# A change to a kernel

A Trainium2 kernel in raw Bass. Each change is traced through the code before it is run; then its result is given, and at the end why.

## The inputs

From the reference program:

~~~python
D_MODEL = 1024
BATCH = 1
SEQ = 512
DEPTH = 1
HEAD_DIM = 64
N_HEADS_A = 8
N_KV_A = 2
N_HEADS_B = 8
N_KV_B = 2
WIDTH_A = N_HEADS_A * HEAD_DIM
WIDTH_B = N_HEADS_B * HEAD_DIM
MIX_WIDTH = WIDTH_A + WIDTH_B
Q_BLOCK = 128
WINDOW = 128
GRID_W = 64
ROPE_THETA = 10000.0
EPS = 1e-6
D_FF = ((8 * D_MODEL + 3 * 256 - 1) // (3 * 256)) * 256
IN_COLS = (N_HEADS_A + 2 * N_KV_A + N_HEADS_B + 2 * N_KV_B) * HEAD_DIM
SPLITS = tuple(int(s) for s in np.cumsum([WIDTH_A, N_KV_A * HEAD_DIM, N_KV_A * HEAD_DIM,
                                           WIDTH_B, N_KV_B * HEAD_DIM])[:])
PLE_DIM = 256
D_POOL = D_MODEL // 2
POOL_WINDOWS = (2, 4, 8, 16)
N_POOL_GROUPS = len(POOL_WINDOWS)
POOL_GROUP_DIM = D_POOL // N_POOL_GROUPS
SB_HEADS = 8
SB_HEAD_DIM = 64
D_SB = SB_HEADS * SB_HEAD_DIM
D_FF_2 = ((8 * D_MODEL // 3 + 255) // 256) * 256
D_IN = D_POOL + 3 * D_SB + 2 * D_MODEL
RMS_EPS = 1e-6
_drawn_inputs = setup_inputs
def setup_inputs(seed=0):
    out = dict(first_inputs(seed))
    for name, value in second_inputs(seed + 1).items():
        if name != "x":
            out[name + "_2"] = value
    return out
def setup_inputs(seed=0):
    import zlib
    import numpy as np
    out = dict(_drawn_inputs(seed))
    spreads = {}
    factors = {'sink_b': 8.0,
     'norm_mix_2': 7.882,
     'pool_scale_2': 8.0,
     'norm_ffn_2': 19.236,
     'norm_ple_2': 64.0,
     'norm_final_2': 7.431,
     'p_2': 3.765,
     'w_ple_gate_2': 5.641,
     'w_ple_proj_2': 3.772}
    for name, (base, spread) in spreads.items():
        noise = np.random.default_rng([zlib.crc32(name.encode()), seed]).standard_normal(out[name].shape)
        drawn = base * np.exp(spread * noise) if base else spread * noise
        out[name] = __import__('jax').numpy.asarray(drawn.astype(out[name].dtype))
    for name, factor in factors.items():
        out[name] = (out[name] * factor).astype(out[name].dtype)
    return out
~~~

## The kernel

This version passes the check below. Parts that the changes do not touch are left out, as marked.

~~~python
D = 1024
S = 512
P = 128
KD = D // P
FF = 2816
KF = FF // P
HD = 64
NH = 8
NB = S // P
EPS = 1e-6
SCALE = HD ** -0.5
POOL_WINDOWS = (2, 4, 8, 16)
PADW = 16
RAW = 2048
NEG = -3.0e38
DOWN_TILES = KF // 2
UNITS_IN1, UNITS_OUT1 = 6, 4
UNITS_FF, UNITS_DOWN = 2 * (KF // 2), 2 * KD
UNITS_IN2, UNITS_POOL, UNITS_BRANCH, UNITS_OUT2 = 16, 2, 2, 4
U_IN1 = 0
U_OUT1 = U_IN1 + UNITS_IN1
U_FF1 = U_OUT1 + UNITS_OUT1
U_DOWN1 = U_FF1 + UNITS_FF
U_IN2 = U_DOWN1 + UNITS_DOWN
U_POOL = U_IN2 + UNITS_IN2
U_BRA = U_POOL + UNITS_POOL
U_BRB = U_BRA + UNITS_BRANCH
# ... lines 28 to 30 left out
U_PLEP = U_DOWN2 + UNITS_DOWN
U_PLEG = U_PLEP + 1
N_UNITS = U_PLEG + 4
NORM_A_STEP = 38
LN_EXP, SILU, SIGMOID = "natural_log_exp_and_others", "silu_and_others", "sigmoid_and_others"
GAINS = ["norm_mix_pre", "norm_mix_post", "norm_ffn_pre", "norm_ffn_post", "norm_mix_2", "norm_ffn_2",
         "norm_ple_2", "norm_final_2", "group_norm_a", "group_norm_b", "pool_scale_2"]
GAIN_W = [KD] * 8 + [4] * 3
GAIN_AT = {n: sum(GAIN_W[:i]) for i, n in enumerate(GAINS)}
G_QN = sum(GAIN_W)
G_KN = G_QN + 1
G_SINK = G_QN + 2
G_COLS = G_SINK + NH
C_ID, C_ONE, C_HONE, C_ROT, C_TRI, C_NEG1, C_SMASK = (P * i for i in range(7))
C_MASK = 7 * P
C_COSA, C_SINA, C_COSB, C_SINB = (9 * P + S * i for i in range(4))
C_INVC = 9 * P + 4 * S
C_COLS = C_INVC + 4 * PADW
ORDER1 = [4, 5, 0, 1, 2, 3, 10, 11, 6, 7, 8, 9]
V1 = [5, 11]
NORMED = [4, 0, 1, 2, 3]
ROPED = [c for c in ORDER1 if c not in V1]
ORDER2 = [*range(8, 12), *range(4, 8), *range(12, 16), *range(0, 4), *range(16, 32)]
STEPS = [(0, h, b, 0, NB) for h in range(NH) for b in range(NB)] + [
    (1, h, b, max(b - 1, 0), min(b + 2, NB)) for h in range(NH) for b in range(NB)]
def build(nc, xT, pT, weights, gains, consts, outT):
# ... lines 57 to 60 left out
    ACT = mybir.ActivationFunctionType
    ALU = mybir.AluOpType
    AX = mybir.AxisListType
    ctx = ExitStack()
    with ctx:
        def sb(name, shape, dt=f32, stack=ctx):
            return stack.enter_context(nc.sbuf_tensor(name, shape, dt))
        def sem(name):
            return ctx.enter_context(nc.semaphore(name))
        X = sb("X", [P, KD, S])
# ... lines 71 to 82 left out
            diag = sb("diag", [P, NB, P], stack=shared)
        factors_sb = sb("factors_sb", [P, S])
        stat = sb("stat", [P, 5, NB])
        with ExitStack() as lowpart:
            h_lo = sb("h_lo", [P, KD, S], f32r, lowpart)
        F = sb("F", [P, KD, S])
        h_hi = sb("h_hi", [P, KD, S], f32r)
        with ExitStack() as st:
            with ExitStack() as st2:
                F1 = sb("F1", [P, KD, S], stack=st2)
            QA = sb("QA", [P, 4, S], stack=st)
            QB = sb("QB", [P, 4, S], stack=st)
            KDA = sb("KDA", [P, 2, S], stack=st)
            KDB = sb("KDB", [P, 2, S], stack=st)
            VA = sb("VA", [P, NB, P], stack=st)
            VB = sb("VB", [P, NB, P], stack=st)
            c1 = sb("c1", [P, C_COLS], stack=st)
            with ExitStack() as st2:
                OT = sb("OT", [P, 8, S], stack=st2)
            y = sb("y", [P, 2, S], stack=st)
            ysq = sb("ysq", [P, 2, S], stack=st)
            rt = sb("rt", [P, 6, S], stack=st)
            prob = sb("prob", [P, 3, S], stack=st)
            ident_r = sb("ident_r", [P, P], f32r, st)
            mask_r = sb("mask_r", [P, 2, P], f32r, st)
            PT = sb("PT", [P, 2, NB, S], stack=st)
            nmax = sb("nmax", [P, 64], stack=st)
            den = sb("den", [P, 64], stack=st)
            rden = sb("rden", [P, 64], stack=st)
        with ExitStack() as st:
            mid_hi = sb("mid_hi", [P, KF, S], f32r, st)
            mid_lo = sb("mid_lo", [P, KF, S], f32r, st)
        with ExitStack() as st:
# ... lines 116 to 128 left out
            GA = sb("GA", [P, KD, S], stack=st)
            GB = sb("GB", [P, KD, S], stack=st)
            UP = sb("UP", [P, 4, S], stack=st)
            OB = sb("OB", [P, 4, S], stack=st)
            c2 = sb("c2", [P, 3 * P + 4 * PADW], stack=st)
        with ExitStack() as st:
            PP = sb("PP", [P, KD, S], stack=st)
            OUT = sb("OUT", [P, KD, S], stack=st)
        ps = ctx.enter_context(nc.psum_tensor("ps", [P, 8, S], f32))
        R_BANK, SS_BANK = 4, 5
        GROUP_A_BANK = 7
# ... lines 140 to 144 left out
        gain_landed, c0_landed, c1_landed, c2_landed, p_landed = (
            sem(n) for n in ("gain_landed", "c0_landed", "c1_landed", "c2_landed", "p_landed"))
        p_hi_ready, p_lo_ready = sem("p_hi_ready"), sem("p_lo_ready")
        dve_self, act_self, pool_self = sem("dve_self"), sem("act_self"), sem("pool_self")
        ysq_ready, rot_done, hsum_done, hvar_ready, hguess_ready, rope_done, v_ready = (
            sem(n) for n in ("ysq_ready", "rot_done", "hsum_done", "hvar_ready", "hguess_ready", "rope_done",
                             "v_ready"))
        vtr_done = sem("vtr_done")
        masks_ready, s_done, nmax_ready, exp_done, pn_ready, tr_done, pt_ready, av_done, ot_ready = (
            sem(n) for n in ("masks_ready", "scores_done", "negmax_ready", "exp_done", "prob_normed", "transposed",
                             "pt_ready", "av_done", "ot_ready"))
        z_done, ln_done, sp_ready, sp_masked, cum_done, a_done, av2_done, ob_ready = (
            sem(n) for n in ("z_done", "ln_done", "sp_ready", "sp_masked", "cum_done", "a_done", "av2_done", "ob_ready"))
        v2tr_done, v2_ready = sem("v2tr_done"), sem("v2_ready")
# ... lines 159 to 166 left out
            def __init__(self, sem, base=0):
                self.sem, self.base = sem, base
            def __call__(self, n):
                return self.sem, self.base + n
        NORM_EVENTS = ("squares",
# ... lines 172 to 182 left out
        class Norm:
            def __init__(self, n, kind, before):
                self.n, self.before = n, before
                self.r_bank, self.ss_bank = R_BANK, SS_BANK
                (self.squares, self.summed, self.total, self.var, self.guess, self.diag, self.factor, self.f32,
                 self.hi, self.lo) = (Count(norm_sems[e], norm_counts[e]) for e in NORM_EVENTS)
                n_f32 = {"split": n, "late": 1, "added": n, "final": 0}[kind]
                self.factor_used = self.f32(n_f32)
                for e in NORM_EVENTS:
                    norm_counts[e] += (n if e in ("squares", "summed") else n_f32 if e == "f32" else
                                       (n if kind in ("split", "late") else 0) if e in ("hi", "lo") else 1)
        norms = []
        for n, kind in ((KD, "split"), (4, "split"), (4, "split"), (KD, "added"), (KD, "late"), (KD, "added"),
                        (KD, "late"), (KD, "late"), (KD, "split"), (KD, "final")):
# ... lines 197 to 200 left out
        PHASES = [("in1", 12, "A", 4, 1), ("out1", KD, "A", 4, 1), ("ff1", 2 * KF, "D", 4, 1),
# ... lines 202 to 205 left out
        GROUP, EVAC, BEFORE, BASE = {}, {}, {}, {}
# ... lines 207 to 217 left out
        USED = []
# ... lines 219 to 226 left out
        def gcol(name, k):
            c = GAIN_AT[name] + k
            return gain[:, c:c + 1]
        def tiles_of(u):
            if U_DOWN1 <= u < U_IN2 or U_DOWN2 <= u < U_PLEP:
                return DOWN_TILES
            return 2 if U_POOL <= u < U_BRA else 16
        @block.sync
        def _(sp):
            def load(u, slot, width, first=False):
                if not first:
                    sp.wait_ge(lo_ready, u - 1)
                sp.dma_start(w_raw[slot][:, 0:width * P], weights[bass.ds(u, 1), :, 0:width * P]
                             if not isinstance(u, int) else weights[u, :, 0:width * P]
                             ).then_inc(raw_landed[slot], 16)
# ... lines 242 to 247 left out
            def run(start, n):
                with sp.Fori(0, n // 2) as i:
                    for slot in range(2):
                        u = i * 2 + (start + slot)
                        sp.wait_ge(lo_ready, u - 1)
                        sp.dma_start(w_raw[slot][:, 0:tiles_of(start) * P],
                                     weights[bass.ds(u, 1), :, 0:tiles_of(start) * P]
                                     ).then_inc(raw_landed[slot], 16)
# ... lines 256 to 269 left out
            def sum_squares(nm):
                if nm.before is not None:
                    pool.wait_ge(*nm.before.total(1))
                nc.gpsimd.memset(sqsum[:, :], 0.0).then_inc(nm.summed.sem, 1)
                for j in range(nm.n - 1):
                    pool.wait_ge(*nm.squares(j + 1))
                    pool.wait_ge(*nm.summed(j + 1))
                    nc.gpsimd.tensor_tensor(sqsum[:, :], sqsum[:, :], sq[:, j % 2, :], ALU.add
                                            ).then_inc(nm.summed.sem, 1)
            def zero_masked(t):
                for at in (0, 512, 896, 1024):
                    v = t[:, at:at + P]
                    last = nc.gpsimd.affine_select(out=v, in_=v, compare_op=ALU.is_gt, fill=0.0, base=0,
                                                   pattern=[[1, P]], channel_multiplier=-1)
                return last
# ... lines 285 to 292 left out
        def _(pe):
            def mm(out, lhsT, rhs, start=True, stop=True, loose=False):
                return nc.tensor.matmul(out, lhsT, rhs, start=start, stop=stop, skip_group_check=loose)
            def three(bank, slot, t, hi, lo, start, stop):
                whi, wlo = w_hi[slot][:, t * P:(t + 1) * P], w_lo[slot][:, t * P:(t + 1) * P]
                mm(ps[:, bank, :], whi, hi, start, False)
                mm(ps[:, bank, :], whi, lo, False, False)
                return mm(ps[:, bank, :], wlo, hi, False, stop)
            def wait_bank(phase, j):
                if BEFORE[phase, j]:
                    e, n = BEFORE[phase, j]
                    pe.wait_ge(evac_act if e == "A" else evac_dve, n)
            def group(slot, t0, ks, bank, hi, lo, start=True, stop=True, ready=None):
                for n, k in enumerate(ks):
                    if ready is not None:
                        pe.wait_ge(ready[0], ready[1] + k + 1)
                    last = three(bank, slot, t0 + n, hi[:, k, :], lo[:, k, :], start and n == 0,
                                 stop and n == len(ks) - 1)
                last.then_inc(group_done, 1)
            def first_unit(phase, u, ks, hi, lo, readies):
                for j in range(2):
                    wait_bank(phase, j)
                pe.wait_ge(lo_ready, u + 1)
                for n, (k, ready) in enumerate(zip(ks, readies)):
                    pe.wait_ge(*ready)
                    for j in range(2):
                        last = three(j, u % 2, j * len(ks) + n, hi[:, k, :], lo[:, k, :], n == 0, n == len(ks) - 1)
                        if n == len(ks) - 1:
                            last.then_inc(group_done, 1)
            def parts_of(count):
                return [count(k + 1) for k in KS]
            def unit(phase, u, j0, nchunks, ks, hi, lo, after=None):
                pe.wait_ge(lo_ready, u + 1)
                for c in range(nchunks):
                    wait_bank(phase, j0 + c)
                    group(u % 2, c * len(ks), ks, (j0 + c) % 4, hi, lo)
                    if after:
                        after(j0 + c)
            def total(nm):
                for src, ready, n in ((sqsum[:, :], nm.summed, nm.n), (sq[:, (nm.n - 1) % 2, :], nm.squares, nm.n)):
                    pe.wait_ge(*ready(n))
                    for b in range(NB):
                        last = mm(ps[:, nm.ss_bank, b:b + 1], src[:, b * P:(b + 1) * P], ones[:, 0:1],
                                  ready is nm.summed and b == 0, True, loose=True)
                last.then_inc(nm.total.sem, 1)
            def factor(nm):
                pe.wait_ge(*nm.diag(1))
                if nm.before is not None:
                    pe.wait_ge(*nm.before.factor_used)
                mm(ps[:, nm.r_bank, :], ones[:, :], diag[:, :, :]).then_inc(nm.factor.sem, 1)
            KS = range(KD)
            pe.wait_ge(c0_landed, 32)
            total(n_mix_pre)
            factor(n_mix_pre)
            def free_item(j):
                if j >= 0:
                    if ORDER1[j] in V1:
                        pe.wait_ge(v_ready, V1.index(ORDER1[j]) + 1)
                    else:
                        pe.wait_ge(rope_done, ROPED.index(ORDER1[j]) + 1)
            def item(j):
                if j < 0:
# ... lines 355 to 357 left out
                if j == 0:
                    pe.wait_ge(*n_mix_pre.lo(KD))
                    pe.wait_ge(c1_landed, 16)
                pe.wait_ge(evac_act, EVAC["in1", j][1])
                if c in V1:
                    for b in range(NB):
                        last = nc.tensor.transpose(ps[:, 4 + j % 2, b * P:(b + 1) * P],
                                                   y[:, j % 2, b * P:(b + 1) * P], ident[:, :])
                    last.then_inc(vtr_done, 1)
                    return
                mm(ps[:, 4 + j % 2, :], c1[:, C_ROT:C_ROT + P], y[:, j % 2, :]).then_inc(rot_done, 1)
                if c in NORMED:
                    pe.wait_ge(ysq_ready, NORMED.index(c) + 1)
                    mm(ps[:, 6 + j % 2, :], c1[:, C_HONE:C_HONE + P], ysq[:, j % 2, :]).then_inc(hsum_done, 1)
            first_unit("in1", 0, KS, h_hi, h_lo, parts_of(n_mix_pre.lo))
            for u in range(1, UNITS_IN1):
                unit("in1", u, 2 * u, 2, KS, h_hi, h_lo,
                     after=lambda j: (item(0) if j == 2 else None, item(j - 1)))
            item(11)
            pe.wait_ge(rope_done, len(ROPED))
            pe.wait_ge(v_ready, 2)
            pe.wait_ge(evac_act, EVAC["in1", 11][1])
            def scores(s):
                if s >= 64:
                    return
                kind, h, b, k0, k1 = STEPS[s]
                if s >= 3:
                    pe.wait_ge(exp_done, s - 2)
                q, kd = (QA, KDA) if kind == 0 else (QB, KDB)
                r, w, bank = HD * (h % 2), (k1 - k0) * P, s % 3
                last = mm(ps[:, bank, 0:w], q[r:r + HD, h // 2, b * P:(b + 1) * P],
                          kd[r:r + HD, h // 4, k0 * P:k1 * P], True, kind == 0, loose=kind == 1)
                if kind:
                    if b:
                        mm(ps[:, bank, 0:P], ident_r[:, :], mask_r[:, 0, :], False, True, loose=True)
                    if b + 1 < NB:
                        mm(ps[:, bank, w - P:w], ident_r[:, :], mask_r[:, 1, :], False, True, loose=True)
                    last = mm(ps[:, bank, w:w + 1], ident[:, :], gain[:, G_SINK + h:G_SINK + h + 1], False, True,
# ... lines 396 to 437 left out
            def ffn(phase, down, u_ff, u_down, nm, mids0):
# ... lines 439 to 442 left out
                with pe.Fori(1, KF // 2) as i:
                    for half in range(2):
                        for c in range(2):
                            pe.wait_ge(lo_ready, i * 2 + (u_ff + 1 + half))
                            pe.wait_ge(evac_dve, i * 4 + (d0 - 3 + 2 * half + c))
                            group(half, c * KD, KS, 2 * half + c, h_hi, h_lo)
                g0, a0, d0 = BASE[down]
                pe.wait_ge(evac_dve, d0)
                def chunk(j, c, ready=None):
                    for part in range(2):
                        pe.wait_ge(lo_ready, j * 2 + (u_down + part + 1))
                        group(part, 0, range(part * DOWN_TILES, (part + 1) * DOWN_TILES), c, mid_hi, mid_lo,
                              part == 0, part == 1, ready)
# ... lines 456 to 467 left out
            def vee(i):
                pe.wait_ge(evac_dve, EVAC["in2", 8 + i][1])
                if i >= 2:
                    pe.wait_ge(v2_ready, i - 1)
                for b in range(NB):
                    last = nc.tensor.transpose(ps[:, 4 + i % 2, b * P:(b + 1) * P],
                                               hf[:, i % 2, b * P:(b + 1) * P], ident[:, :])
                last.then_inc(v2tr_done, 1)
# ... lines 476 to 480 left out
            Z = ps[:, 4:7, :].rearrange("p b s -> p (b s)")
            AHEAD = 4
            def three_rows(slot, t0, bank, k0, k1):
                for k in range(k0, k1):
                    last = three(bank, slot, t0 + k, h_hi[:, k, :], h_lo[:, k, :], k == 0, k == KD - 1)
                return last
            ZAT = [0, 512, 1024, 896]
# ... lines 488 to 549 left out
        def _(act):
            n_self = [0]
            def link(ins):
                n_self[0] += 1
                ins.then_inc(act_self, 1)
                act.wait_ge(act_self, n_self[0])
            def af(out, in_, func, **kw):
                return nc.scalar.activation(out, in_, func, **kw)
            def split(u, slot=None, width=None):
                slot = u % 2 if slot is None else slot
                width = tiles_of(u) if width is None else width
                half = u // 2 if isinstance(u, int) else None
                act.wait_ge(raw_landed[slot], 16 * (half + 1))
                if u >= 2:
                    act.wait_ge(group_done, USED[u - 2])
                af(w_hi[slot][:, 0:width * P], w_raw[slot][:, 0:width * P], ACT.Copy).then_inc(hi_ready, 1)
            def square(nm, j, src):
                if j >= 2:
                    act.wait_ge(*nm.summed(j))
                af(sq[:, j % 2, :], src, ACT.Square).then_inc(nm.squares.sem, 1)
            def tables(name):
                nc.scalar.preload_act_table_set(name)
            def guess(nm):
                act.wait_ge(*nm.var(1))
                link(af(stat[:, 1, :], stat[:, 0, :], ACT.Ln))
                af(stat[:, 2, :], stat[:, 1, :], ACT.Exp, scale=-0.5).then_inc(nm.guess.sem, 1)
            def high_one(nm, dst, k, n0):
                act.wait_ge(*nm.f32(k + 1))
                af(dst[:, n0 + k, :], hf[:, k % 2, :], ACT.Copy).then_inc(nm.hi.sem, 1)
            def high(nm, dst, n0=0):
                for k in range(nm.n):
                    high_one(nm, dst, k, n0)
            def late_part(nm, name, k):
                square(nm, k, X[:, k, :])
                af(h_hi[:, k, :], X[:, k, :], ACT.Copy, scale=gcol(name, k)).then_inc(nm.hi.sem, 1)
            def late_factors(nm):
                act.wait_ge(*nm.factor(1))
                af(factors_sb[:, :], ps[:, nm.r_bank, :], ACT.Copy).then_inc(nm.f32.sem, 1)
            tables(LN_EXP)
            act.dma_start(gain[:, :], gains[:, :]).then_inc(gain_landed, 16)
            act.dma_start(ident[:, :], consts[:, C_ID:C_ID + P]).then_inc(c0_landed, 16)
            act.dma_start(ones[:, :], consts[:, C_ONE:C_ONE + P]).then_inc(c0_landed, 16)
            act.dma_start(hf[:, :, :], pT.rearrange("(k p) s -> p k s", p=P)).then_inc(p_landed, 16)
            act.dma_start(c1[:, :], consts[:, :]).then_inc(c1_landed, 16)
            act.wait_ge(gain_landed, 16)
            for k in range(KD):
                act.wait_ge(x_landed[k // 2], 16)
                square(n_mix_pre, k, X[:, k, :])
            act.wait_ge(p_landed, 16)
            af(p_hi[:, :, :], hf[:, :, :], ACT.Copy).then_inc(p_hi_ready, 1)
            guess(n_mix_pre)
            split(0)
            split(1)
            high(n_mix_pre, h_hi)
            def free_item(j):
                if j >= 0:
                    if ORDER1[j] in V1:
                        act.wait_ge(v_ready, V1.index(ORDER1[j]) + 1)
                    else:
                        act.wait_ge(rope_done, ROPED.index(ORDER1[j]) + 1)
            def finish(j):
                c = ORDER1[j]
                if c in V1:
                    act.wait_ge(vtr_done, V1.index(c) + 1)
                    af((VA if c == 5 else VB)[:, :, :], ps[:, 4 + j % 2, :].rearrange("p (b c) -> p b c", b=NB),
                       ACT.Copy).then_inc(v_ready, 1)
                elif c in NORMED:
                    act.wait_ge(hvar_ready, NORMED.index(c) + 1)
                    link(af(rt[:, 4, :], rt[:, 3, :], ACT.Ln))
                    af(rt[:, 4, :], rt[:, 4, :], ACT.Exp, scale=-0.5).then_inc(hguess_ready, 1)
            for j in range(12):
                c = ORDER1[j]
                act.wait_ge(group_done, GROUP["in1", j])
                free_item(j - 2)
                if c in NORMED:
                    af(ysq[:, j % 2, :], ps[:, j % 4, :], ACT.Square).then_inc(ysq_ready, 1)
                    g = gain[:, G_KN:G_KN + 1] if c == 4 else gain[:, G_QN:G_QN + 1]
                    af(y[:, j % 2, :], ps[:, j % 4, :], ACT.Copy, scale=g).then_inc(evac_act, 1)
                else:
                    af(y[:, j % 2, :], ps[:, j % 4, :], ACT.Copy).then_inc(evac_act, 1)
                if j % 2:
                    split(j // 2 + 2)
                if j:
                    finish(j - 1)
            finish(11)
            def copy_pt(s):
                kind, h, b, k0, k1 = STEPS[s]
                g = s // 4
                act.wait_ge(tr_done, s + 1)
                if g >= 2 and s % 4 == 0:
                    act.wait_ge(av_done, g - 1)
                n = k1 - k0
                af(PT[:, g % 2, k0:k1, b * P:(b + 1) * P],
                   ps[:, 3 + s % 2, 0:n * P].rearrange("p (b c) -> p b c", b=n), ACT.Copy).then_inc(pt_ready, 1)
            def copy_out(c):
                act.wait_ge(av_done, 2 * c + 2)
                af(OT[:, c, :], ps[:, 5 + c % 2, :], ACT.Copy).then_inc(ot_ready, 1)
            def square_group(nm, c0, j):
                act.wait_ge(ot_ready, c0 + j + 1)
                square(nm, j, OT[:, c0 + j, :])
            af(ident_r[:, :], ident[:, :], ACT.Copy).then_inc(masks_ready, 1)
            af(mask_r[:, :, :], c1[:, C_MASK:C_MASK + 2 * P].rearrange("p (m c) -> p m c", m=2), ACT.Copy
               ).then_inc(masks_ready, 1)
            for s, (kind, h, b, k0, k1) in enumerate(STEPS):
                w = (k1 - k0) * P + kind
                act.wait_ge(nmax_ready, s + 1)
                if s >= 3:
                    act.wait_ge(tr_done, s - 2)
# ... lines 658 to 677 left out
            for j in range(KD):
                act.wait_ge(group_done, GROUP["out1", j])
                square(n_mix_post, j, ps[:, j % 4, :])
                af(F1[:, j, :], ps[:, j % 4, :], ACT.Copy).then_inc(evac_act, 1)
                if j % 2:
                    split(U_OUT1 + j // 2 + 2)
# ... lines 684 to 688 left out
            def ffn(phase, u_ff, mids0, nm):
                g0, a0, d0 = BASE[phase]
                def turn(i, last=False):
                    first = isinstance(i, int) and i == 0
                    for half in range(2):
                        if last:
                            split(u_ff + 2 * i + 2 + half)
                        else:
                            act.wait_ge(raw_landed[half], i * 16 + 16 * (u_ff // 2 + 2))
                            act.wait_ge(group_done, i * 4 + (g0 + 2 + 2 * half))
                            af(w_hi[half][:, :], w_raw[half][:, :], ACT.Copy).then_inc(hi_ready, 1)
                        if half:
                            continue
# ... lines 702 to 706 left out
                        for c in range(2):
                            act.wait_ge(prod_ready, i * 2 + (mids0 + 1 + c))
                            af(mid_hi[:, bass.ds(i * 2 + c, 1), :] if not isinstance(i, int)
                               else mid_hi[:, 2 * i + c, :], hf[:, c, :], ACT.Copy).then_inc(prod_hi, 1)
                turn(0)
                with act.Fori(1, KF // 2 - 1) as i:
# ... lines 713 to 717 left out
            def down_chunk(phase, u0, j, epilogue):
                act.wait_ge(group_done, GROUP[phase, j] - 1)
                split(u0 + 2 * j + 2)
                act.wait_ge(group_done, GROUP[phase, j])
                epilogue(j)
                split(u0 + 2 * j + 3)
            def down1(j):
                square(n_ffn_post, j, ps[:, j % 2, :])
                af(F[:, j, :], ps[:, j % 2, :], ACT.Copy).then_inc(evac_act, 1)
# ... lines 727 to 735 left out
            def finish_vee(i):
                act.wait_ge(v2tr_done, i + 1)
                af(V2[:, :, i * P:(i + 1) * P], ps[:, 4 + i % 2, :].rearrange("p (b c) -> p b c", b=NB),
                   ACT.Copy).then_inc(v2_ready, 1)
# ... lines 740 to 746 left out
            Z = ps[:, 4:7, :].rearrange("p b s -> p (b s)")[:, 0:1280]
            def copy_ob(c):
                act.wait_ge(av2_done, 2 * c + 2)
                af(OB[:, c, :], ps[:, 7, :], ACT.Copy).then_inc(ob_ready, 1)
            def pl_high(i):
                act.wait_ge(pooled, i + 1)
                af(pl_hi[:, i, :], UP[:, i, :], ACT.Copy).then_inc(pl_hi_ready, 1)
# ... lines 754 to 770 left out
            def yb_high(i):
                act.wait_ge(ob_ready, i + 1)
                act.wait_ge(group_done, GROUP["in2", 31])
                af(h_hi[:, 4 + i, :], OB[:, i, :], ACT.Copy).then_inc(yb_hi, 1)
# ... lines 775 to 810 left out
            def down2(j):
                act.wait_ge(evac_dve, EVAC["down2", j][1])
                square(n_ple, j, X[:, j, :])
# ... lines 814 to 837 left out
        def _(dve):
            n_self = [0]
            def mark(ins):
                n_self[0] += 1
                ins.then_inc(dve_self, 1)
                return n_self[0]
            def link(ins):
                dve.wait_ge(dve_self, mark(ins))
            def tt(out, a, b, op):
                return nc.vector.tensor_tensor(out, a, b, op)
            def ts(out, a, s1, op0, s2=None, op1=None):
                return (nc.vector.tensor_scalar(out, a, s1, s2, op0, op1) if op1 is not None
                        else nc.vector.tensor_scalar(out, a, s1, None, op0))
            def stt(out, a, s, b, op0, op1):
                return nc.vector.scalar_tensor_tensor(out=out, in0=a, scalar=s, in1=b, op0=op0, op1=op1)
            def low(out, full, hi):
                return tt(out, full, hi.bitcast(f32), ALU.subtract)
            def split(u):
                slot, width = u % 2, tiles_of(u)
                dve.wait_ge(hi_ready, u + 1)
                low(w_lo[slot][:, 0:width * P], w_raw[slot][:, 0:width * P], w_hi[slot][:, 0:width * P]
                    ).then_inc(lo_ready, 1)
            def refine(out, v, r0):
                link(stt(out, v, -0.5, r0, ALU.mult, ALU.mult))
                link(tt(out, out, r0, ALU.mult))
                return stt(out, out, 1.5, r0, ALU.add, ALU.mult)
            def variance(nm, width=D):
                dve.wait_ge(*nm.total(1))
                ts(stat[:, 0, :], ps[:, nm.ss_bank, 0:NB], 1.0 / width, ALU.mult, EPS, ALU.add
                   ).then_inc(nm.var.sem, 1)
            def factors(nm):
                dve.wait_ge(*nm.guess(1))
                link(refine(stat[:, 3, :], stat[:, 0, :], stat[:, 2, :]))
                for b in range(NB):
                    last = ts(diag[:, b, :], ident[:, :], stat[:, 3, b:b + 1], ALU.mult)
                last.then_inc(nm.diag.sem, 1)
            def apply_one(nm, src, name, dst_hi, dst_lo, k, n0):
                if k < nm.n:
                    if k == 0:
                        dve.wait_ge(*nm.factor(1))
                    if k >= 2:
                        dve.wait_ge(*nm.lo(k - 1))
                    stt(hf[:, k % 2, :], src[:, k, :], gcol(name, k), ps[:, nm.r_bank, :], ALU.mult, ALU.mult
                        ).then_inc(nm.f32.sem, 1)
                if k:
                    dve.wait_ge(*nm.hi(k))
                    low(dst_lo[:, n0 + k - 1, :], hf[:, (k - 1) % 2, :], dst_hi[:, n0 + k - 1, :]
                        ).then_inc(nm.lo.sem, 1)
            def apply(nm, src, name, dst_hi, dst_lo, n0=0):
                for k in range(nm.n + 1):
                    apply_one(nm, src, name, dst_hi, dst_lo, k, n0)
            def late_low(nm, name, k):
                dve.wait_ge(*nm.hi(k + 1))
                stt(h_lo[:, k, :], X[:, k, :], gcol(name, k), h_hi[:, k, :].bitcast(f32), ALU.mult, ALU.subtract
                    ).then_inc(nm.lo.sem, 1)
            def scaled(bank, out, scale=None):
                if scale is None:
                    return tt(out, bank, factors_sb[:, :], ALU.mult)
                return stt(out, bank, scale, factors_sb[:, :], ALU.mult, ALU.mult)
            def apply_post(nm, f, name, added, late, late_name):
                dve.wait_ge(*nm.factor(1))
                for k in range(KD + 2):
# ... lines 900 to 904 left out
                    if 1 <= k <= KD:
                        dve.wait_ge(*nm.f32(k))
                        tt(X[:, k - 1, :], X[:, k - 1, :], hf[:, (k - 1) % 2, :], ALU.add).then_inc(x_new[0], 1)
                    if k >= 2:
                        late_low(late, late_name, k - 2)
            dve.wait_ge(p_hi_ready, 1)
            low(p_lo[:, :, :], hf[:, :, :], p_hi[:, :, :]).then_inc(p_lo_ready, 1)
            dve.wait_ge(c0_landed, 32)
            dve.wait_ge(gain_landed, 16)
# ... lines 914 to 917 left out
            apply(n_mix_pre, X, "norm_mix_pre", h_hi, h_lo)
            dve.wait_ge(c1_landed, 16)
            def rope(j):
                c = ORDER1[j]
                if c in V1:
                    return
                normed, key = c in NORMED, c in (4, 10)
                cos, sin = (C_COSA, C_SINA) if normed else (C_COSB, C_SINB)
                scale = 1.0 if normed or key else SCALE
                i_roped = ROPED.index(c)
                if i_roped:
                    dve.wait_ge(rope_done, i_roped)
                dve.wait_ge(rot_done, i_roped + 1)
                stt(rt[:, 0, :], y[:, j % 2, :], scale, c1[:, cos:cos + S], ALU.mult, ALU.mult)
                m = mark(stt(rt[:, 1, :], ps[:, 4 + j % 2, :], scale, c1[:, sin:sin + S], ALU.mult, ALU.mult))
                if normed:
                    dve.wait_ge(hsum_done, NORMED.index(c) + 1)
                    ts(rt[:, 3, :], ps[:, 6 + j % 2, :], 1.0 / HD, ALU.mult, EPS, ALU.add).then_inc(hvar_ready, 1)
                dve.wait_ge(dve_self, m)
                if normed:
                    link(tt(rt[:, 2, :], rt[:, 0, :], rt[:, 1, :], ALU.add))
                    dve.wait_ge(hguess_ready, NORMED.index(c) + 1)
                    link(refine(rt[:, 5, :], rt[:, 3, :], rt[:, 4, :]))
                if not key:
                    if normed:
                        last = stt(QA[:, c, :], rt[:, 2, :], SCALE, rt[:, 5, :], ALU.mult, ALU.mult)
                    else:
                        last = tt(QB[:, c - 6, :], rt[:, 0, :], rt[:, 1, :], ALU.add)
                else:
                    for kv in range(2):
                        for half in range(2):
                            i = slice(HD * kv, HD * kv + HD)
                            o = slice(HD * half, HD * half + HD)
                            if normed:
                                last = tt(KDA[o, kv, :], rt[i, 2, :], rt[i, 5, :], ALU.mult)
                            else:
                                last = tt(KDB[o, kv, :], rt[i, 0, :], rt[i, 1, :], ALU.add)
                last.then_inc(rope_done, 1)
            for u in range(UNITS_IN1):
                if u:
                    rope(2 * u - 1)
                split(u + 2)
                rope(2 * u)
            rope(11)
            def negmax(s):
                if s >= 64:
                    return
                kind, h, b, k0, k1 = STEPS[s]
                dve.wait_ge(s_done, s + 1)
                nc.vector.tensor_reduce(nmax[:, s:s + 1], ps[:, s % 3, 0:(k1 - k0) * P + kind], AX.X, ALU.max,
                                        negate=True).then_inc(nmax_ready, 1)
            negmax(0)
            negmax(1)
            for s, (kind, h, b, k0, k1) in enumerate(STEPS):
                w = (k1 - k0) * P
                dve.wait_ge(exp_done, s + 1)
                link(nc.vector.reciprocal(rden[:, s:s + 1], den[:, s:s + 1]))
                ts(prob[:, s % 3, 0:w], prob[:, s % 3, 0:w], rden[:, s:s + 1], ALU.mult).then_inc(pn_ready, 1)
                negmax(s + 2)
                if s == NORM_A_STEP + 5:
# ... lines 978 to 990 left out
            def ffn(phase, u_ff, mids0, nm):
# ... lines 992 to 994 left out
                def turn(i, last=False):
                    first = isinstance(i, int) and i == 0
                    for half in range(2):
                        if last:
                            split(u_ff + 2 * i + 2 + half)
                        else:
                            dve.wait_ge(hi_ready, i * 2 + (u_ff + 3 + half))
                            low(w_lo[half][:, :], w_raw[half][:, :], w_hi[half][:, :]).then_inc(lo_ready, 1)
                        if half:
                            continue
# ... lines 1005 to 1011 left out
                        for c in range(2):
# ... lines 1013 to 1017 left out
                            dve.wait_ge(evac_dve, i * 4 + (d0 + 3 + c))
                            tt(hf[:, c, :], hf[:, c, :], sq[:, c, :], ALU.mult).then_inc(prod_ready, 1)
                        for c in range(2):
                            dve.wait_ge(prod_hi, i * 2 + (mids0 + 1 + c))
                            at = 2 * i + c if isinstance(i, int) else bass.ds(i * 2 + c, 1)
                            low(mid_lo[:, at, :], hf[:, c, :], mid_hi[:, at, :]).then_inc(prod_lo, 1)
                turn(0)
                with dve.Fori(1, KF // 2 - 1) as i:
# ... lines 1026 to 1035 left out
            def chunk2(j):
                dve.wait_ge(group_done, GROUP["in2", j])
                if 10 <= j < 12:
                    dve.wait_ge(v2tr_done, j - 9)
                dst = (K2[:, j, :] if j < 4 else Q2[:, j - 4, :] if j < 8 else hf[:, j % 2, :] if j < 12 else
                       UP[:, j - 12, :] if j < 16 else (GA if j < 24 else GB)[:, j % 8, :])
                scaled(ps[:, j % 4, :], dst, SCALE if 4 <= j < 8 else None).then_inc(evac_dve, 1)
# ... lines 1043 to 1066 left out
            Z = ps[:, 4:7, :].rearrange("p b s -> p (b s)")[:, 0:1280]
# ... lines 1068 to 1140 left out
    half = HD // 2
# ... lines 1142 to 1158 left out
    for ang, cos, sin in ((ang_a, C_COSA, C_SINA), (ang_b, C_COSB, C_SINB)):
# ... lines 1160 to 1164 left out
def tiles(w, order=None):
    k, n = w.shape
    t = w.reshape(k // P, P, n // P, P).transpose(2, 0, 1, 3)
    return t if order is None else t[order]
def pack(ts, per):
    import numpy as np
    ts = ts.reshape(-1, per, P, P).transpose(0, 2, 1, 3).reshape(-1, P, per * P)
    return np.pad(ts, ((0, 0), (0, 0), (0, RAW - per * P)))
def pack_pairs(a, b):
    import numpy as np
    return np.stack([pack(tiles(a), 16), pack(tiles(b), 16)], 1).reshape(-1, P, RAW)
def kernel(**inputs):
# ... lines 1177 to 1207 left out
    args = [nc.dram_tensor(n, v.shape, mybir.dt.from_np(v.dtype), kind="ExternalInput").ap()
            for n, v in arrays.items()]
    args.append(nc.dram_tensor("out_t", (D, S), mybir.dt.float32, kind="ExternalOutput").ap())
# ... lines 1211 to 1214 left out
~~~

## The check

Each version is built for the chip and then run in the instruction-level simulator with its race detector on. The run must end, and the outputs must be finite and agree with the reference within bounds. A version can fail by a data race, a semaphore race, a deadlock, NaN or inf, wrong values, a read of memory that it has not written, or a refusal by the build. The simulator fills memory that was never written with NaN and refuses most reads of bytes that still belong to an earlier tile. The race detector takes semaphore waits and drains, with what follows from them, as order. Queue order serves between TensorE's matmuls and transposes, except in the row-tile case below; on another engine it does not order a compute instruction's write after an earlier compute instruction's read, whatever the distance. It also counts as data races, when nothing orders them, two engines on one PSUM bank and 32-partition quadrant, reads included; two matmuls from different row tiles of one tiling mode into one bank and quadrant; and two Pool instructions in which different Q7 cores both read or both write the same 16 partitions, the cores being counted from each operand's start partition. A wait on an engine's compute instruction covers its earlier compute instructions. Most reads of SBUF or PSUM bytes last written under another tensor's name are refused, padding included.

## Change 1, to the kernel above

~~~diff
--- before.py
+++ after.py
@@ -41,11 +41,12 @@
 G_KN = G_QN + 1
 G_SINK = G_QN + 2
 G_COLS = G_SINK + NH
-C_ID, C_ONE, C_HONE, C_ROT, C_TRI, C_NEG1, C_SMASK = (P * i for i in range(7))
-C_MASK = 7 * P
-C_COSA, C_SINA, C_COSB, C_SINB = (9 * P + S * i for i in range(4))
-C_INVC = 9 * P + 4 * S
-C_COLS = C_INVC + 4 * PADW
+C_ID, C_ONE, C_TRI, C_NEG1, C_SMASK = (P * i for i in range(5))
+C_INVC = 5 * P
+C1_AT = C_INVC + 4 * PADW
+C_HONE, C_ROT, C_MASK = C1_AT, C1_AT + P, C1_AT + 2 * P
+C_COSA, C_SINA, C_COSB, C_SINB = (C1_AT + 4 * P + S * i for i in range(4))
+C_COLS = C_SINB + S
 ORDER1 = [4, 5, 0, 1, 2, 3, 10, 11, 6, 7, 8, 9]
 V1 = [5, 11]
 NORMED = [4, 0, 1, 2, 3]
@@ -86,26 +87,31 @@
         with ExitStack() as lowpart:
             h_lo = sb("h_lo", [P, KD, S], f32r, lowpart)
         F = sb("F", [P, KD, S])
+        with ExitStack() as highpart:
+            OT = sb("OT", [P, 8, S], stack=highpart)
         h_hi = sb("h_hi", [P, KD, S], f32r)
         with ExitStack() as st:
             with ExitStack() as st2:
                 F1 = sb("F1", [P, KD, S], stack=st2)
-            QA = sb("QA", [P, 4, S], stack=st)
-            QB = sb("QB", [P, 4, S], stack=st)
-            KDA = sb("KDA", [P, 2, S], stack=st)
-            KDB = sb("KDB", [P, 2, S], stack=st)
+            QA = sb("QA", [P, NH, S], f32r, st)
+            QB = sb("QB", [P, NH, S], f32r, st)
+            KA = sb("KA", [P, 2, 2, S], f32r, st)
+            KB = sb("KB", [P, 2, 2, S], f32r, st)
             VA = sb("VA", [P, NB, P], stack=st)
             VB = sb("VB", [P, NB, P], stack=st)
-            c1 = sb("c1", [P, C_COLS], stack=st)
             with ExitStack() as st2:
-                OT = sb("OT", [P, 8, S], stack=st2)
+                c1 = sb("c1", [P, C_COLS - C1_AT], stack=st2)
+            sb("c1_masks", [P, C_COSA - C1_AT], stack=st)
+            with ExitStack() as st2:
+                prob = sb("prob", [P, 3, S], stack=st2)
+            sb("c1_tables", [P, 4 * S], stack=st)
+            with ExitStack() as st2:
+                PT = sb("PT", [P, 2, NB, S], stack=st2)
             y = sb("y", [P, 2, S], stack=st)
             ysq = sb("ysq", [P, 2, S], stack=st)
             rt = sb("rt", [P, 6, S], stack=st)
-            prob = sb("prob", [P, 3, S], stack=st)
             ident_r = sb("ident_r", [P, P], f32r, st)
             mask_r = sb("mask_r", [P, 2, P], f32r, st)
-            PT = sb("PT", [P, 2, NB, S], stack=st)
             nmax = sb("nmax", [P, 64], stack=st)
             den = sb("den", [P, 64], stack=st)
             rden = sb("rden", [P, 64], stack=st)
@@ -149,7 +155,7 @@
         ysq_ready, rot_done, hsum_done, hvar_ready, hguess_ready, rope_done, v_ready = (
             sem(n) for n in ("ysq_ready", "rot_done", "hsum_done", "hvar_ready", "hguess_ready", "rope_done",
                              "v_ready"))
-        vtr_done = sem("vtr_done")
+        vtr_done, roped, roped_hi = sem("vtr_done"), sem("roped"), sem("roped_hi")
         masks_ready, s_done, nmax_ready, exp_done, pn_ready, tr_done, pt_ready, av_done, ot_ready = (
             sem(n) for n in ("masks_ready", "scores_done", "negmax_ready", "exp_done", "prob_normed", "transposed",
                              "pt_ready", "av_done", "ot_ready"))
@@ -365,10 +371,10 @@
                                                    y[:, j % 2, b * P:(b + 1) * P], ident[:, :])
                     last.then_inc(vtr_done, 1)
                     return
-                mm(ps[:, 4 + j % 2, :], c1[:, C_ROT:C_ROT + P], y[:, j % 2, :]).then_inc(rot_done, 1)
+                mm(ps[:, 4 + j % 2, :], c1[:, C_ROT - C1_AT:C_ROT - C1_AT + P], y[:, j % 2, :]).then_inc(rot_done, 1)
                 if c in NORMED:
                     pe.wait_ge(ysq_ready, NORMED.index(c) + 1)
-                    mm(ps[:, 6 + j % 2, :], c1[:, C_HONE:C_HONE + P], ysq[:, j % 2, :]).then_inc(hsum_done, 1)
+                    mm(ps[:, 6 + j % 2, :], c1[:, C_HONE - C1_AT:C_HONE - C1_AT + P], ysq[:, j % 2, :]).then_inc(hsum_done, 1)
             first_unit("in1", 0, KS, h_hi, h_lo, parts_of(n_mix_pre.lo))
             for u in range(1, UNITS_IN1):
                 unit("in1", u, 2 * u, 2, KS, h_hi, h_lo,
@@ -383,10 +389,11 @@
                 kind, h, b, k0, k1 = STEPS[s]
                 if s >= 3:
                     pe.wait_ge(exp_done, s - 2)
-                q, kd = (QA, KDA) if kind == 0 else (QB, KDB)
-                r, w, bank = HD * (h % 2), (k1 - k0) * P, s % 3
-                last = mm(ps[:, bank, 0:w], q[r:r + HD, h // 2, b * P:(b + 1) * P],
-                          kd[r:r + HD, h // 4, k0 * P:k1 * P], True, kind == 0, loose=kind == 1)
+                q, k = (QA, KA) if kind == 0 else (QB, KB)
+                w, bank = (k1 - k0) * P, s % 3
+                for part in range(2):
+                    last = mm(ps[:, bank, 0:w], q[:, h, b * P:(b + 1) * P], k[:, part, h // 4, k0 * P:k1 * P],
+                              part == 0, kind == 0 and part == 1, loose=kind == 1)
                 if kind:
                     if b:
                         mm(ps[:, bank, 0:P], ident_r[:, :], mask_r[:, 0, :], False, True, loose=True)
@@ -590,7 +597,7 @@
             act.dma_start(ident[:, :], consts[:, C_ID:C_ID + P]).then_inc(c0_landed, 16)
             act.dma_start(ones[:, :], consts[:, C_ONE:C_ONE + P]).then_inc(c0_landed, 16)
             act.dma_start(hf[:, :, :], pT.rearrange("(k p) s -> p k s", p=P)).then_inc(p_landed, 16)
-            act.dma_start(c1[:, :], consts[:, :]).then_inc(c1_landed, 16)
+            act.dma_start(c1[:, :], consts[:, C1_AT:]).then_inc(c1_landed, 16)
             act.wait_ge(gain_landed, 16)
             for k in range(KD):
                 act.wait_ge(x_landed[k // 2], 16)
@@ -617,8 +624,21 @@
                     act.wait_ge(hvar_ready, NORMED.index(c) + 1)
                     link(af(rt[:, 4, :], rt[:, 3, :], ACT.Ln))
                     af(rt[:, 4, :], rt[:, 4, :], ACT.Exp, scale=-0.5).then_inc(hguess_ready, 1)
+            def high_qk(j):
+                if j < 0 or ORDER1[j] in V1:
+                    return
+                c = ORDER1[j]
+                act.wait_ge(roped, ROPED.index(c) + 1)
+                for i in range(2):
+                    rows = slice(HD * i, HD * i + HD)
+                    if c in (4, 10):
+                        dst = (KA if c == 4 else KB)[rows, 0, i, :]
+                    else:
+                        dst = QA[rows, 2 * c + i, :] if c in NORMED else QB[rows, 2 * (c - 6) + i, :]
+                    af(dst, rt[rows, 2, :], ACT.Copy).then_inc(roped_hi, 1)
             for j in range(12):
                 c = ORDER1[j]
+                high_qk(j - 2)
                 act.wait_ge(group_done, GROUP["in1", j])
                 free_item(j - 2)
                 if c in NORMED:
@@ -631,7 +651,9 @@
                     split(j // 2 + 2)
                 if j:
                     finish(j - 1)
+            high_qk(10)
             finish(11)
+            high_qk(11)
             def copy_pt(s):
                 kind, h, b, k0, k1 = STEPS[s]
                 g = s // 4
@@ -648,7 +670,7 @@
                 act.wait_ge(ot_ready, c0 + j + 1)
                 square(nm, j, OT[:, c0 + j, :])
             af(ident_r[:, :], ident[:, :], ACT.Copy).then_inc(masks_ready, 1)
-            af(mask_r[:, :, :], c1[:, C_MASK:C_MASK + 2 * P].rearrange("p (m c) -> p m c", m=2), ACT.Copy
+            af(mask_r[:, :, :], c1[:, C_MASK - C1_AT:C_MASK - C1_AT + 2 * P].rearrange("p (m c) -> p m c", m=2), ACT.Copy
                ).then_inc(masks_ready, 1)
             for s, (kind, h, b, k0, k1) in enumerate(STEPS):
                 w = (k1 - k0) * P + kind
@@ -922,7 +944,7 @@
                 if c in V1:
                     return
                 normed, key = c in NORMED, c in (4, 10)
-                cos, sin = (C_COSA, C_SINA) if normed else (C_COSB, C_SINB)
+                cos, sin = (at - C1_AT for at in ((C_COSA, C_SINA) if normed else (C_COSB, C_SINB)))
                 scale = 1.0 if normed or key else SCALE
                 i_roped = ROPED.index(c)
                 if i_roped:
@@ -934,31 +956,41 @@
                     dve.wait_ge(hsum_done, NORMED.index(c) + 1)
                     ts(rt[:, 3, :], ps[:, 6 + j % 2, :], 1.0 / HD, ALU.mult, EPS, ALU.add).then_inc(hvar_ready, 1)
                 dve.wait_ge(dve_self, m)
-                if normed:
-                    link(tt(rt[:, 2, :], rt[:, 0, :], rt[:, 1, :], ALU.add))
-                    dve.wait_ge(hguess_ready, NORMED.index(c) + 1)
-                    link(refine(rt[:, 5, :], rt[:, 3, :], rt[:, 4, :]))
-                if not key:
-                    if normed:
-                        last = stt(QA[:, c, :], rt[:, 2, :], SCALE, rt[:, 5, :], ALU.mult, ALU.mult)
+                if not normed:
+                    tt(rt[:, 2, :], rt[:, 0, :], rt[:, 1, :], ALU.add).then_inc(roped, 1)
+                    return
+                link(tt(rt[:, 2, :], rt[:, 0, :], rt[:, 1, :], ALU.add))
+                dve.wait_ge(hguess_ready, NORMED.index(c) + 1)
+                link(refine(rt[:, 5, :], rt[:, 3, :], rt[:, 4, :]))
+                stt(rt[:, 2, :], rt[:, 2, :], 1.0 if key else SCALE, rt[:, 5, :], ALU.mult, ALU.mult
+                    ).then_inc(roped, 1)
+            def low_qk(j):
+                if j < 0 or ORDER1[j] in V1:
+                    return
+                c = ORDER1[j]
+                dve.wait_ge(roped_hi, 2 * ROPED.index(c) + 2)
+                for i in range(2):
+                    rows, other = slice(HD * i, HD * i + HD), slice(HD * (1 - i), HD * (1 - i) + HD)
+                    t = rt[rows, 2, :]
+                    if c in (4, 10):
+                        k = KA if c == 4 else KB
+                        nc.vector.tensor_copy(k[other, 0, i, :], k[rows, 0, i, :])
+                        low(k[rows, 1, i, :], t, k[rows, 0, i, :])
+                        last = low(k[other, 1, i, :], t, k[rows, 0, i, :])
                     else:
-                        last = tt(QB[:, c - 6, :], rt[:, 0, :], rt[:, 1, :], ALU.add)
-                else:
-                    for kv in range(2):
-                        for half in range(2):
-                            i = slice(HD * kv, HD * kv + HD)
-                            o = slice(HD * half, HD * half + HD)
-                            if normed:
-                                last = tt(KDA[o, kv, :], rt[i, 2, :], rt[i, 5, :], ALU.mult)
-                            else:
-                                last = tt(KDB[o, kv, :], rt[i, 0, :], rt[i, 1, :], ALU.add)
+                        q, h = (QA, 2 * c + i) if c in NORMED else (QB, 2 * (c - 6) + i)
+                        last = low(q[other, h, :], t, q[rows, h, :])
                 last.then_inc(rope_done, 1)
             for u in range(UNITS_IN1):
                 if u:
+                    low_qk(2 * u - 2)
                     rope(2 * u - 1)
                 split(u + 2)
+                low_qk(2 * u - 1)
                 rope(2 * u)
+            low_qk(10)
             rope(11)
+            low_qk(11)
             def negmax(s):
                 if s >= 64:
                     return
~~~

### Trace

1. Hunks in order.
   - Constants: the columns are reordered. `C_ID, C_ONE, C_TRI, C_NEG1, C_SMASK` and `C_INVC` come first, then `C1_AT`, then HONE, ROT, MASK and the four tables.
   - Allocation: `OT` moves under `h_hi`. `QA`/`QB` become f32r `[P, 8, S]`, and `KA`/`KB` (`[P, 2, 2, S]`, f32r) replace `KDA`/`KDB`. `c1` shrinks and shares bytes with `prob`; `PT` shares bytes with `y`, `ysq` and `rt`.
   - Semaphores: `roped` and `roped_hi` are new.
   - PE: `c1` column offsets; scores become two 128-row matmuls.
   - ACT: the `c1` load is narrower; `high_qk` is new, called at the head of each trip and twice after the loop; the mask offset changes.
   - DVE: `rope` ends in `roped`; `low_qk` is new and carries `rope_done`; the loop order around `split` changes.

2. Constants. `C_INVC` = 5P = 640, `C1_AT` = 640 + 64 = 704, and `C_COLS` = 704 + 512 + 2048 = 3264, so `c1` holds 2560 columns. Relative to `C1_AT`, HONE is 0, ROT 128, MASK 256 to 512 and the tables start at 512. The printed reads subtract `C1_AT` each time. The filling of the array in `constants` is partly left out; its visible loop goes by the names.

3. Allocation of `c1`, `prob` and `PT`. `c1` is 10 KiB. The placeholder `c1_masks` takes 2 KiB of it, and `prob` takes the next 6 KiB, which is `C_COSA`, `C_SINA` and `C_COSB`. Does the first write of `prob` race with the table reads? The exp step waits on `nmax_ready`, a DVE increment issued after every `rope`, and a wait covers DVE's earlier instructions. The masks read by `mask_r` lie outside `prob`. Closed by `act.wait_ge(nmax_ready, s + 1)`.

4. `PT` is 16 KiB over `y` (4), `ysq` (4) and `rt` rows 0 to 3 (8). Its first write follows `act.wait_ge(tr_done, s + 1)`. PE reaches that transpose after `pe.wait_ge(rope_done, len(ROPED))` and `v_ready`, which cover the DVE reads of `rt` and `y`. ACT's own reads of `rt` in `high_qk` are passed through `roped_hi` to DVE and on to `rope_done`. No unordered pair appears.

5. `OT` and `h_hi` are 16 KiB each at one address. `copy_out` writes after `av_done`, behind all in1 matmuls on PE. When the group norm writes `h_hi`, `high_one` waits `nm.f32(k + 1)`, set by the DVE `stt` that reads the source. ACT's earlier squares reach ACT again through `squares`, the total, the factor and `f32`. The chunk offsets passed in the calls are in left-out lines.

6. Score arithmetic. For head h = 2c + i, `QA[rows]` holds the high part and `QA[other]` the low part. `KA[:, 0, kv]` holds the high key in both halves and `KA[:, 1, kv]` the low key in both. The two matmuls sum (qhi + qlo)·khi and (qhi + qlo)·klo. Flags: part 0 starts and part 1 accumulates; for kind 1 neither stops, and the mask and sink matmuls follow with `start` false. The sink column is outside the first matmul's columns, where `start` has cleared the bit over the bank, so it overwrites, as the Trainium skill's PSUM page describes.

7. Operands of the new DVE work. In `low(q[other, h, :], t, q[rows, h, :])` both SBUF inputs start at partition 0 or both at 64, so the VectorE page's different-quadrant hazard does not arise. The ACT copies write f32r from `rt` as the other high parts do. `tensor_copy(k[other, 0, i, :], k[rows, 0, i, :])` reads bytes that ACT wrote, behind the `roped_hi` wait.

8. Counts. `ROPED` = [4, 0, 1, 2, 3, 10, 6, 7, 8, 9]. `high_qk` adds 2 to `roped_hi` per roped chunk, and `low_qk` waits `2 * ROPED.index(c) + 2`, which matches. `rope` waits `rope_done` for the previous item before reusing `rt`, and DVE issues the previous `low_qk` before each `rope`. So DVE alone is in a consistent order.

9. The question left is whether ACT and DVE can wait on each other around `split`. The lines on ACT, within trip j:
   - `high_qk(j - 2)`
   - `free_item(j - 2)`, which waits `rope_done` to `ROPED.index(ORDER1[j - 2]) + 1` for a roped chunk
   - `if j % 2: split(j // 2 + 2)`, which increments `hi_ready`.

   On DVE, within trip u: `low_qk(2 * u - 2)`, `rope(2 * u - 1)`, `split(u + 2)`, `low_qk(2 * u - 1)`, `rope(2 * u)`. DVE's `split` begins with `dve.wait_ge(hi_ready, u + 1)`, with u the unit number.

10. First trips. DVE u = 0: `split(2)` waits `hi_ready` 3, given by ACT at j = 1, where `free_item(-1)` does nothing. Then `rope(0)`. DVE u = 1: `low_qk(0)` needs `high_qk(0)`, at the head of ACT j = 2; it raises `rope_done` to 1. `rope(1)` returns because `ORDER1[1]` = 5 is a V chunk. `split(3)` waits `hi_ready` 4, from ACT j = 3. There `free_item(1)` waits only `v_ready`, given by ACT's own `finish(1)` in trip 2. The trip passes.

11. Middle trip, DVE u = 2. `low_qk(2)` takes `roped_hi` 4 from `high_qk(2)` in ACT j = 4 and raises `rope_done` to 2, which lets `free_item(2)` go. `rope(3)` runs, with `hguess_ready` from `finish(3)` at the end of ACT j = 4, and raises `roped` to 3. DVE then issues `split(4)`, which waits `hi_ready` 5.

12. ACT j = 5: `high_qk(3)` waits `roped` 3, met, and raises `roped_hi` to 6. Then `free_item(3)`: `ORDER1[3]` = 1, `ROPED.index(1)` = 2, so it waits `rope_done` 3. That increment belongs to `low_qk(3)`, which DVE issues after `split(4)`. ACT's increment of `hi_ready` to 5 is in `split(4)` (5 // 2 + 2 = 4), after `free_item(3)`.

13. Could another increment open either wait? `hi_ready` has risen by `split(0)`, `split(1)` and the splits at j = 1 and 3: four. `rope_done` has risen by `low_qk(0)` and `low_qk(2)`: two. The removed `rope` tail raised `rope_done` inside `rope(3)`, ahead of `split(4)`; the new code places that increment behind it. Each queue is in order, so neither wait can be passed: ACT waits for DVE's `low_qk(3)`, and DVE waits for ACT's `split(4)`.

14. PE gives no escape: `free_item` and `item` on PE only read these counts. The later trips u = 3 and u = 5 hold the same pattern (j = 7 with item 5, j = 11 with item 9) but are not reached.

15. Weighing. The aliasing, the flags and the operand rules close on the printed waits. The ACT and DVE cycle at j = 5 and u = 2 depends on no schedule and comes before attention starts, so the forecast is a hang in the first projection phase.

Verdict before the run: it deadlocks (chance of passing: 3 in 100).

### Result

The version deadlocked.

~~~text
DeadlockException: Deadlock detected!
simulate(): machine quiescent with 10 timeline(s) still parked — deadlock:
  Core 0: DVE waits for ACT, ACT waits for DVE.
  The program has branches, so an instruction said to be still to come may never run.
  Core 0: DVE is stuck at I-6279 (TensorTensor, kernel.py:869): hi_ready (Sem102) is 4 and must be >= 5. ACT I-4876 (Activation, kernel.py:564) would add 1, but comes 3 instructions after I-4872, where ACT is stuck; 80 more instructions would add to it.
  Core 0: ACT is stuck at I-4872 (Activation, kernel.py:564): rope_done (Sem126) is 2 and must be >= 3. DVE I-6282 (TensorTensor, kernel.py:869) would add 1, but comes 2 instructions after I-6279, where DVE is stuck; 7 more instructions would add to it.
  Core 0: SP is stuck at I-7761 (FusedRegOps, just before kernel.py:259): lo_ready (Sem103) is 4 and must be >= 5. DVE I-6279 (TensorTensor, kernel.py:869) would add 1, but DVE is stuck at it; 80 more instructions would add to it.
  Core 0: PE is stuck at I-703 (EventSemaphore, just before kernel.py:301): rope_done (Sem126) is 2 and must be >= 3. DVE I-6282 (TensorTensor, kernel.py:869) would add 1, but comes 2 instructions aft
~~~

## Trying a fix

Steps 11 to 13 found it: DVE parks in `split(4)` at `hi_ready` 4 of 5, ACT in `free_item(3)` at `rope_done` 2 of 3. `low_qk(2 * u - 1)` must precede `split(u + 2)`; its `roped_hi` wait needs only `high_qk`, ahead of ACT's `free_item`. The same swap mends u = 3 and 5.

~~~diff
--- before.py
+++ after.py
@@ -986,6 +986,6 @@
                     low_qk(2 * u - 2)
                     rope(2 * u - 1)
+                low_qk(2 * u - 1)
                 split(u + 2)
-                low_qk(2 * u - 1)
                 rope(2 * u)
             low_qk(10)
~~~

In ACT trip 2u + 1, `high_qk(2 * u - 1)` needs only `roped` from the preceding `rope`; `low_qk` then opens `free_item`, and ACT's `split` opens DVE's. Even items already follow that order, and the tail pairs `low_qk(10)` and `low_qk(11)` with their high parts. No count or space changes. The risk is what the hang hid: the aliases of `OT`, `prob` and `PT`, the left-out constant loads, and the accuracy of f32r scores. Chance of passing: 85 in 100.

The patched version passed the check.

The run confirms that the wait cycle is gone and that nothing it hid fails this check; the patched version was not run on a chip. The swap cures the fault: the count that ACT awaits is now raised ahead of DVE's own wait. No part of the change is lost.

## Why change 1 failed

An instruction behind a blocked wait in its engine's queue cannot run: the rule rests on the Trainium skill's PSUM page (strict FIFO on ScalarE and VectorE), and the cycle follows from the code. The Trainium skill's page on debugging hangs lists unsatisfiable waits as a cause, so a chip would hang too (not run).

The trace in hindsight. The forecast was right, and by the right cause; steps 11 to 13 decided it. Step 2 rested on the partly left-out `constants`, and step 5 on left-out call offsets. The failing run stopped before attention, so it settled neither these nor the aliasing and score steps. The patched version keeps those lines and passes the simulator, which supports steps 2 to 8 there; on a chip they are not run. The further instances in step 14, u = 3 and u = 5, were not reached in the failing run; the patched version passes them with the same moved line.

To carry over. When a change moves an increment later in an engine's queue, check that no wait now ahead of it depends, directly or through other engines, on work that another engine queues behind its own wait for that increment. Run the trips by hand at least to the first one where both waits are live, since early trips may skip one of them.
